# Gate-table construction, routed-value weight staging and cached low-order weight parts: work moved between Vector, Scalar and GpSimd

A Trainium2 kernel in Tile, reviewed for correctness before it was run.

## The reference

~~~python
import jax, jax.numpy as jnp
from jax import lax
import numpy as np
D_MODEL = 1024
BATCH = 1
SEQ = 1024
DEPTH = 1
PLE_DIM = 256
LRU_WIDTH = D_MODEL
LRU_BLOCKS = 8
LRU_BLOCK = LRU_WIDTH // LRU_BLOCKS
CONV_WIDTH = 4
LRU_C = 8.0
GLA_HEADS = 4
GLA_DK = D_MODEL // 2 // GLA_HEADS
GLA_DV = D_MODEL // GLA_HEADS
GLA_GATE_RANK = 16
GLA_TAU = 16.0
GLA_CHUNK = 64
PEER_HEADS = 8
PEER_KEYS = 128
PEER_EXPERTS = PEER_KEYS * PEER_KEYS
PEER_TOPK = 16
PEER_QDIM = 128
PEER_HALF = PEER_QDIM // 2
PEER_TOKEN_BLOCK = 128
DN_ALPHA = (2.0 * DEPTH) ** 0.25
DN_BETA = (8.0 * DEPTH) ** -0.25
LN_EPS = 1e-5
RMS_EPS = 1e-6
IN_SPLITS = (LRU_WIDTH, LRU_WIDTH, GLA_HEADS * GLA_DK, GLA_HEADS * GLA_DK,
             GLA_HEADS * GLA_DV, GLA_HEADS * GLA_DV, GLA_GATE_RANK, D_MODEL, D_MODEL)
IN_WIDTH = sum(IN_SPLITS)
kernel_name = "hawk_gla_peer_deepnorm_hybrid"
def layer_norm(x, g, b):
    xf = x.astype(jnp.float32)
    mu = jnp.mean(xf, axis=-1, keepdims=True)
    var = jnp.mean(jnp.square(xf - mu), axis=-1, keepdims=True)
    return ((xf - mu) * lax.rsqrt(var + LN_EPS) * g.astype(jnp.float32) + b.astype(jnp.float32)).astype(x.dtype)
def causal_depthwise_conv(x, w, b):
    y = lax.conv_general_dilated(
        x, w[:, None, :].astype(x.dtype), window_strides=(1,), padding=[(CONV_WIDTH - 1, 0)],
        dimension_numbers=("NWC", "WIO", "NWC"), feature_group_count=x.shape[-1])
    return y + b.astype(x.dtype)
def rg_lru(u, w_r, b_r, w_i, b_i, lam):
    B, S, W = u.shape
    uf = u.astype(jnp.float32)
    ub = uf.reshape(B, S, LRU_BLOCKS, LRU_BLOCK)
    r = jax.nn.sigmoid(jnp.einsum("bsnc,ncd->bsnd", ub, w_r.astype(jnp.float32)) + b_r.astype(jnp.float32)).reshape(B, S, W)
    i = jax.nn.sigmoid(jnp.einsum("bsnc,ncd->bsnd", ub, w_i.astype(jnp.float32)) + b_i.astype(jnp.float32)).reshape(B, S, W)
    log_a = -LRU_C * r * jax.nn.softplus(-lam.astype(jnp.float32))
    a = jnp.exp(log_a)
    mult = jnp.sqrt(-jnp.expm1(2.0 * log_a))
    inp = mult * (i * uf)
    def combine(c1, c2):
        a1, b1 = c1
        a2, b2 = c2
        return a1 * a2, a2 * b1 + b2
    _, h = lax.associative_scan(combine, (a, inp), axis=1)
    return h
def gla_chunked(q, k, v, log_f):
    B, S, H, _ = q.shape
    n = S // GLA_CHUNK
    def to_chunks(t):
        return t.reshape(B, n, GLA_CHUNK, H, t.shape[-1]).transpose(1, 0, 3, 2, 4)
    qc, kc, vc, gc = to_chunks(q), to_chunks(k), to_chunks(v), to_chunks(log_f)
    causal = jnp.tril(jnp.ones((GLA_CHUNK, GLA_CHUNK), dtype=bool))[:, :, None]
    def step(state, inp):
        q_, k_, v_, g_ = inp
        b = jnp.cumsum(g_, axis=2)
        b_last = b[:, :, -1:, :]
        o_inter = jnp.einsum("bhcd,bhde->bhce", q_ * jnp.exp(b), state)
        diff = b[:, :, :, None, :] - b[:, :, None, :, :]
        decay = jnp.exp(jnp.where(causal, diff, -jnp.inf))
        attn = jnp.einsum("bhid,bhjd,bhijd->bhij", q_, k_, decay)
        o = o_inter + jnp.einsum("bhij,bhje->bhie", attn, v_)
        new_state = (jnp.exp(b_last[:, :, 0, :, None]) * state
                     + jnp.einsum("bhcd,bhce->bhde", k_ * jnp.exp(b_last - b), v_))
        return new_state, o
    state0 = jnp.zeros((B, H, q.shape[-1], v.shape[-1]), jnp.float32)
    _, o = lax.scan(step, state0, (qc, kc, vc, gc))
    return o.transpose(1, 0, 3, 2, 4).reshape(B, S, H, v.shape[-1])
def hybrid_mixer(x, w_in, conv_w, conv_b, lru_wr, lru_br, lru_wi, lru_bi, lru_lambda,
                 gla_wf2, gla_bf, gla_norm_g, w_out):
    B, S, _ = x.shape
    z = x @ w_in
    offs = [int(o) for o in np.cumsum(IN_SPLITS)[:-1]]
    lru_x, lru_y, q, k, v, gla_r, f_low, gate_a, gate_b = jnp.split(z, offs, axis=-1)
    ua = causal_depthwise_conv(lru_x, conv_w, conv_b)
    ha = rg_lru(ua, lru_wr, lru_br, lru_wi, lru_bi, lru_lambda)
    ya = ha.astype(x.dtype) * jax.nn.gelu(lru_y, approximate=False)
    qf = q.astype(jnp.float32).reshape(B, S, GLA_HEADS, GLA_DK) * (GLA_DK ** -0.5)
    kf = k.astype(jnp.float32).reshape(B, S, GLA_HEADS, GLA_DK)
    vf = v.astype(jnp.float32).reshape(B, S, GLA_HEADS, GLA_DV)
    f_logit = f_low.astype(jnp.float32) @ gla_wf2.astype(jnp.float32) + gla_bf.astype(jnp.float32)
    log_f = (jax.nn.log_sigmoid(f_logit) / GLA_TAU).reshape(B, S, GLA_HEADS, GLA_DK)
    o = gla_chunked(qf, kf, vf, log_f)
    o = o * lax.rsqrt(jnp.mean(jnp.square(o), axis=-1, keepdims=True) + RMS_EPS)
    o = o.reshape(B, S, GLA_HEADS * GLA_DV) * gla_norm_g.astype(jnp.float32)
    yb = o.astype(x.dtype) * jax.nn.silu(gla_r)
    m = jax.nn.sigmoid(gate_a) * ya + jax.nn.sigmoid(gate_b) * yb
    return m @ w_out
def peer(x, w_q, sub_keys, u_tab, v_tab):
    B, S, D = x.shape
    T = B * S
    xt = x.reshape(T, D)
    q = (xt @ w_q).astype(jnp.float32).reshape(T, PEER_HEADS, 2, PEER_HALF)
    s = jnp.einsum("thpc,hpkc->thpk", q, sub_keys.astype(jnp.float32))
    top_s, top_i = lax.top_k(s, PEER_TOPK)
    cand_s = (top_s[:, :, 0, :, None] + top_s[:, :, 1, None, :]).reshape(T, PEER_HEADS, PEER_TOPK * PEER_TOPK)
    cand_i = (top_i[:, :, 0, :, None] * PEER_KEYS + top_i[:, :, 1, None, :]).reshape(T, PEER_HEADS, PEER_TOPK * PEER_TOPK)
    best_s, best_pos = lax.top_k(cand_s, PEER_TOPK)
    expert_idx = jnp.take_along_axis(cand_i, best_pos, axis=-1)
    gate = jax.nn.softmax(best_s, axis=-1)
    n_blk = T // PEER_TOKEN_BLOCK
    n_sel = PEER_HEADS * PEER_TOPK
    x_b = xt.reshape(n_blk, PEER_TOKEN_BLOCK, D)
    idx_b = expert_idx.reshape(n_blk, PEER_TOKEN_BLOCK, n_sel)
    gate_b = gate.reshape(n_blk, PEER_TOKEN_BLOCK, n_sel).astype(x.dtype)
    def block(args):
        xb, ib, gb = args
        u = jnp.take(u_tab, ib, axis=0)
        hid = jax.nn.gelu(jnp.einsum("td,ted->te", xb, u), approximate=False)
        vv = jnp.take(v_tab, ib, axis=0)
        return jnp.einsum("te,ted->td", gb * hid, vv)
    out = lax.map(block, (x_b, idx_b, gate_b))
    return out.reshape(B, S, D)
def setup_inputs(seed: int = 0) -> dict:
    key = jax.random.key(seed)
    ks = jax.random.split(key, 24)
    f32 = jnp.float32
    L = DEPTH
    def nrm(k, shape, scale):
        return jax.random.normal(k, shape, f32) * scale
    a_pow = jax.random.uniform(ks[10], (L, LRU_WIDTH), f32, 0.9, 0.999)
    sig = a_pow ** (1.0 / LRU_C)
    lru_lambda = jnp.log(sig) - jnp.log1p(-sig)
    return {
        "x": nrm(ks[0], (BATCH, SEQ, D_MODEL), 1.0),
        "p": nrm(ks[1], (DEPTH, BATCH, SEQ, PLE_DIM), 1.0),
        "w_in": nrm(ks[2], (L, D_MODEL, IN_WIDTH), D_MODEL ** -0.5),
        "conv_w": nrm(ks[3], (L, CONV_WIDTH, LRU_WIDTH), CONV_WIDTH ** -0.5),
        "conv_b": nrm(ks[4], (L, LRU_WIDTH), 0.01),
        "lru_wr": nrm(ks[5], (L, LRU_BLOCKS, LRU_BLOCK, LRU_BLOCK), LRU_BLOCK ** -0.5),
        "lru_br": nrm(ks[6], (L, LRU_BLOCKS, LRU_BLOCK), 0.01),
        "lru_wi": nrm(ks[7], (L, LRU_BLOCKS, LRU_BLOCK, LRU_BLOCK), LRU_BLOCK ** -0.5),
        "lru_bi": nrm(ks[8], (L, LRU_BLOCKS, LRU_BLOCK), 0.01),
        "lru_lambda": lru_lambda,
        "gla_wf2": nrm(ks[9], (L, GLA_GATE_RANK, GLA_HEADS * GLA_DK), GLA_GATE_RANK ** -0.5),
        "gla_bf": nrm(ks[11], (L, GLA_HEADS * GLA_DK), 0.01),
        "gla_norm_g": 1.0 + nrm(ks[12], (L, GLA_HEADS * GLA_DV), 0.02),
        "w_out": nrm(ks[13], (L, D_MODEL, D_MODEL), DN_BETA * D_MODEL ** -0.5),
        "ln1_g": 1.0 + nrm(ks[14], (L, D_MODEL), 0.02),
        "ln1_b": nrm(ks[15], (L, D_MODEL), 0.01),
        "peer_wq": nrm(ks[16], (L, D_MODEL, PEER_HEADS * PEER_QDIM), D_MODEL ** -0.5),
        "peer_subkeys": nrm(ks[17], (L, PEER_HEADS, 2, PEER_KEYS, PEER_HALF), PEER_HALF ** -0.5),
        "peer_u": nrm(ks[18], (L, PEER_EXPERTS, D_MODEL), D_MODEL ** -0.5),
        "peer_v": nrm(ks[19], (L, PEER_EXPERTS, D_MODEL), DN_BETA * PEER_HEADS ** -0.5),
        "ple_gate_w": nrm(ks[20], (L, D_MODEL, D_MODEL), D_MODEL ** -0.5),
        "ple_proj_w": nrm(ks[21], (L, PLE_DIM, D_MODEL), PLE_DIM ** -0.5),
        "ln2_g": 1.0 + nrm(ks[22], (L, D_MODEL), 0.02),
        "ln2_b": nrm(ks[23], (L, D_MODEL), 0.01),
    }
def reference(x, p, w_in, conv_w, conv_b, lru_wr, lru_br, lru_wi, lru_bi, lru_lambda,
              gla_wf2, gla_bf, gla_norm_g, w_out, ln1_g, ln1_b, peer_wq, peer_subkeys,
              peer_u, peer_v, ple_gate_w, ple_proj_w, ln2_g, ln2_b):
    for i in range(DEPTH):
        mix = hybrid_mixer(x, w_in[i], conv_w[i], conv_b[i], lru_wr[i], lru_br[i], lru_wi[i],
                           lru_bi[i], lru_lambda[i], gla_wf2[i], gla_bf[i], gla_norm_g[i], w_out[i])
        x = layer_norm(DN_ALPHA * x + mix, ln1_g[i], ln1_b[i])
        ple = jax.nn.sigmoid(x @ ple_gate_w[i]) * (p[i] @ ple_proj_w[i])
        ffn = peer(x, peer_wq[i], peer_subkeys[i], peer_u[i], peer_v[i])
        x = layer_norm(DN_ALPHA * x + ffn + ple, ln2_g[i], ln2_b[i])
    return x
_first_inputs = setup_inputs
def setup_inputs(seed=0):
    import zlib
    import numpy as np
    out = dict(_first_inputs(seed))
    spreads = {}
    factors = {'conv_b': 4.903,
     'lru_br': 8.0,
     'lru_bi': 8.0,
     'gla_wf2': 2.966,
     'gla_bf': 8.0,
     'gla_norm_g': 8.0,
     'ln1_b': 4.461,
     'ln2_g': 2.822,
     'ln2_b': 5.818}
    for name, (base, spread) in spreads.items():
        noise = np.random.default_rng([zlib.crc32(name.encode()), seed]).standard_normal(out[name].shape)
        drawn = base * np.exp(spread * noise) if base else spread * noise
        out[name] = __import__('jax').numpy.asarray(drawn.astype(out[name].dtype))
    for name, factor in factors.items():
        out[name] = (out[name] * factor).astype(out[name].dtype)
    return out
_drawn_inputs = setup_inputs
def setup_inputs(seed=0):
    import zlib
    import numpy as np
    out = dict(_drawn_inputs(seed))
    spreads = {}
    factors = {'lru_wr': 76.704,
     'lru_br': 200.0,
     'lru_bi': 200.0,
     'gla_bf': 2.781,
     'gla_norm_g': 8.517,
     'ln2_g': 22.429,
     'ln2_b': 22.447,
     'conv_b': 35.016,
     'lru_wi': 31.496,
     'lru_lambda': 37.536,
     'conv_w': 8.0}
    for name, (base, spread) in spreads.items():
        noise = np.random.default_rng([zlib.crc32(name.encode()), seed]).standard_normal(out[name].shape)
        drawn = base * np.exp(spread * noise) if base else spread * noise
        out[name] = __import__('jax').numpy.asarray(drawn.astype(out[name].dtype))
    for name, factor in factors.items():
        out[name] = (out[name] * factor).astype(out[name].dtype)
    return out
~~~

## The kernel before

This version passed the check below.

Parts that the change does not touch are left out, as marked.

~~~python
from contextlib import ExitStack
import concourse.bass as bass
import concourse.tile as tile
from concourse import mybir
from concourse.masks import make_identity
from concourse._compat import with_exitstack
F32 = mybir.dt.float32
F32R = mybir.dt.float32r
BF16 = mybir.dt.bfloat16
I32 = mybir.dt.int32
U32 = mybir.dt.uint32
AF = mybir.ActivationFunctionType
ALU = mybir.AluOpType
AX = mybir.AxisListType
PSUM = bass.MemoryType.PSUM
P = 128
T = 1024
D = 1024
KD = D // P
HT = 512
UT = 256
NH = T // HT
TT = HT // P
HEADS = 8
TOPK = 16
NSEL = HEADS * TOPK
HG = 4
KEYS = 128
ALPHA = 2.0 ** 0.25
LN_EPS = 1e-5
RMS_EPS = 1e-6
NEG = -3.0e38
GT = (0, 1, 6, 7)
DT = (4, 5, 2, 3)
ND = 2
DIRECT = (2, 2)
ROUTE = 100
RATE = (0.8, 0.6, 1.0, 1.2)
V = mybir.EngineType.DVE
PIN = ((), (V,), (), (None,))
LATER = (0, 500, 500, -10000)
ROWS = 7
MORE = 4
KG = 4
RING = 6
LOW = 60
TG = 8
GATES = (2, 1, 4)
ORDER = "GGAGGGGAAAGGAGaaGGGGG"
LEVELS = (1, 2, 4, 8, 16, 32, 64)
@with_exitstack
def kernel_body(ctx: ExitStack, tc: tile.TileContext, a: dict, out: bass.AP, tap=None):
    nc = tc.nc
    const = ctx.enter_context(tc.tile_pool(name="const", bufs=1))
    acts = ctx.enter_context(tc.tile_pool(name="acts", bufs=1))
    peer = ctx.enter_context(tc.tile_pool(name="peer", bufs=1))
    keep = ctx.enter_context(tc.tile_pool(name="keep", bufs=3))
    rt = ctx.enter_context(tc.tile_pool(name="rt", bufs=1))
    small = ctx.enter_context(tc.tile_pool(name="small", bufs=2))
    gath = ctx.enter_context(tc.tile_pool(name="gath", bufs=ROWS))
    ps_f = ctx.enter_context(tc.tile_pool(name="ps_f", bufs=1, space=PSUM))
    dram = ctx.enter_context(tc.tile_pool(name="dram", bufs=1, space=bass.MemoryType.DRAM))
    mctx = ctx.enter_context(ExitStack())
    gla = mctx.enter_context(tc.tile_pool(name="gla", bufs=1))
    wpool = mctx.enter_context(tc.tile_pool(name="wpool", bufs=2))
    mconst = mctx.enter_context(tc.tile_pool(name="mconst", bufs=1))
    late = mctx.enter_context(tc.tile_pool(name="late", bufs=1))
    ps = mctx.enter_context(tc.tile_pool(name="ps", bufs=1, space=PSUM))
    lctx = mctx.enter_context(ExitStack())
    lru = lctx.enter_context(tc.tile_pool(name="lru", bufs=1))
    psg = lctx.enter_context(tc.tile_pool(name="psg", bufs=1, space=PSUM))
    x1_d = dram.tile([T // P, P, D], F32, name="x1_d")
    base_d = dram.tile([T // P, P, D], F32, name="base_d")
    g_d = dram.tile([KEYS // 8, P, HT // 16, 8, 16], F32, name="g_d")
    sc_d = dram.tile([T // P, P, HEADS, 2 * KEYS], F32, name="sc_d")
    xs_d = dram.tile([2, P, KD, (TT - ND) * P], F32, name="xs_d")
    def pz(name):
        return ps.tile([P, 512], F32, name=name, tag="pz", bufs=3)
    ident = const.tile([P, P], F32, name="ident")
    make_identity(nc, ident)
    ones = mconst.tile([P, 1], F32, name="ones")
    nc.vector.memset(ones, 1.0)
    zeros_bf = mconst.tile([P, P], BF16, name="zeros_bf")
    nc.vector.memset(zeros_bf, 0.0)
    def load(name, src, shape):
        t = mconst.tile(shape, F32, name=name)
        nc.sync.dma_start(t, src)
        return t
    def load_x(hf):
        x = []
        for j, t in enumerate(("r", "iu", "c", "gy")):
            raw = lru.tile([P, 2, HT], F32, name="xraw", tag=t)
            nc.sync.dma_start(raw, a["xT"][:, 2 * j:2 * j + 2, hf * HT:(hf + 1) * HT])
            x.append(raw)
        return x
# ... lines 96 to 98 left out
    for n in range(2):
        raw = early[a["w_z"][n].offset] = wpool.tile([P, KD, P], F32, name="raw_zx", tag="wraw")
        nc.sync.dma_start(raw, a["w_z"][n])
    conv_w = load("conv_w", a["conv_w"], [P, 8, 4])
    conv_b = load("conv_b", a["conv_b"], [P, 8])
# ... lines 104 to 109 left out
    def row_bcast(t, src):
        nc.sync.dma_start(t, bass.AP(tensor=src.tensor, offset=src.offset, ap=[[0, P], [1, D]]))
        return t
    iota128 = const.tile([P, P], F32, name="iota128")
    nc.gpsimd.iota(iota128, pattern=[[1, P]], base=0, channel_multiplier=0, allow_small_or_imprecise_dtypes=True)
    iota16 = const.tile([P, TOPK, TOPK * HG], BF16, name="iota16")
    nc.scalar.activation(iota16, iota128[:, :TOPK, None].to_broadcast([P, TOPK, TOPK * HG]), AF.Copy)
    jcol = mconst.tile([P, 1], I32, name="jcol")
    nc.gpsimd.iota(jcol, pattern=[[0, 1]], base=0, channel_multiplier=1)
    j32i = mconst.tile([P, 1], I32, name="j32i")
    nc.vector.tensor_single_scalar(j32i, jcol, 31, op=ALU.bitwise_and)
    irow = mconst.tile([P, 32], I32, name="irow")
    nc.gpsimd.iota(irow, pattern=[[1, 32]], base=0, channel_multiplier=0)
    lmask = mconst.tile([P, 6, 32], F32, name="lmask")
    jsh = mconst.tile([P, 1], I32, name="jsh")
    ish = mconst.tile([P, 32], I32, name="ish")
    jf = mconst.tile([P, 1], F32, name="jf")
    i_f = mconst.tile([P, 32], F32, name="i_f")
    for n, s in enumerate((16, 8, 4, 2, 1)):
# ... lines 129 to 132 left out
        nc.vector.tensor_copy(i_f, ish)
        nc.vector.tensor_scalar(lmask[:, n, :], i_f, jf, 1.0, op0=ALU.subtract, op1=ALU.is_equal)
        nc.vector.tensor_single_scalar(jsh, jsh, 1, op=ALU.bitwise_and)
        nc.vector.tensor_copy(jf, jsh)
        nc.vector.tensor_scalar(jf, jf, 0.0, None, op0=ALU.is_equal)
        nc.vector.tensor_scalar(lmask[:, n, :], lmask[:, n, :], jf, None, op0=ALU.mult)
    nc.vector.tensor_copy(jf, j32i)
    nc.vector.tensor_copy(i_f, irow)
    nc.vector.tensor_scalar(lmask[:, 5, :], i_f, jf, None, op0=ALU.is_equal)
    bmask = mconst.tile([P, 4], F32, name="bmask")
    nc.vector.tensor_single_scalar(jcol, jcol, 5, op=ALU.logical_shift_right)
    nc.vector.tensor_copy(jf, jcol)
    nc.vector.tensor_scalar(bmask, i_f[:, :4], jf, None, op0=ALU.is_equal)
    c4 = mconst.tile([P, 8], F32, name="c4")
    e0 = mconst.tile([P, 8], F32, name="e0")
    e1 = mconst.tile([P, 8], F32, name="e1", tag="jf")
    e2 = mconst.tile([P, 8], F32, name="e2", tag="jsh")
    nc.scalar.activation(e0, lam, AF.Abs)
    nc.scalar.activation(e0, e0, AF.Exp, scale=-1.0)
    nc.vector.tensor_scalar(e1, e0, 2.0, None, op0=ALU.add)
    nc.vector.reciprocal(e1, e1)
# ... lines 154 to 163 left out
    nz = mconst.tile([P, 8], F32, name="nz")
    nc.vector.tensor_scalar(nz, c4, -2.0, None, op0=ALU.mult)
    half = mconst.tile([P, 1], F32, name="half")
    nc.vector.memset(half, 0.5)
    minus1 = mconst.tile([P, 1], F32, name="minus1")
    nc.vector.memset(minus1, -1.0)
    ngla_bf = mconst.tile([P, 4], F32, name="ngla_bf")
    nc.vector.tensor_scalar(ngla_bf, gla_bf, -1.0, None, op0=ALU.mult)
    QK = {}
    for lv in (1, 2, 4, 8, 16):
        QK[lv] = lru.tile([P, UT], F32, name=f"qk{lv}")
        if lv == 1:
            nc.gpsimd.memset(QK[lv], 0.0)
    eps_l = const.tile([P, 32], F32, name="eps_l")[:, 0:1]
    nc.vector.memset(eps_l, LN_EPS)
# ... lines 179 to 204 left out
    def row(name):
        flow["rows"] = flow.get("rows", -1) + 1
        pool = more[0] if more and flow["rows"] % (ROWS + MORE) >= ROWS else gath
        return pool.tile([P, D], F32, name=name, tag="rows")
    def split(h, l, src):
        nc.scalar.activation(h, src, AF.Copy)
        nc.vector.tensor_tensor(l, src, h, op=ALU.subtract)
    def mm3(o, wh, wl, xh, xl, first, last):
        nc.tensor.matmul(o, wh, xh, start=first, stop=False)
        nc.tensor.matmul(o, wh, xl, start=False, stop=False)
        nc.tensor.matmul(o, wl, xh, start=False, stop=last)
    def weights(src, name, shape):
        raw = early.pop(src.offset, None) if name == "zx" else None
        if raw is None:
            raw = wpool.tile(shape, F32, name=f"raw_{name}", tag="wraw")
            nc.sync.dma_start(raw, src)
        h = wpool.tile(shape, F32R, name=f"wh_{name}", tag="wh")
        l = wpool.tile(shape, F32R, name=f"wl_{name}", tag="wl")
        key = (src.tensor.name, src.offset)
        if low.get(key) is not None:
            nc.sync.dma_start(l.bitcast(F32), low[key])
            nc.scalar.activation(h, raw, AF.Copy)
        else:
            split(h, l, raw)
            if key not in low:
                n = len(low)
                low[key] = None
                if n < LOW:
                    low[key] = dram.tile(shape, F32, name=f"low{n}")
                    nc.sync.dma_start(low[key], l.bitcast(F32))
        return h, l
    low = {}
    def matT(src, X, name):
        wh, wl = weights(src, name, [P, KD, P])
# ... lines 239 to 243 left out
    def rows(X):
        return [[x[:, k] for k in range(x.shape[1])] for x in X]
    def mat(src, X, name, kd, done):
        o = [pz(f"p{name}{c}").rearrange("p (c e) -> p c e", c=2) for c in range(TT // 2)]
        n = max(kd // 4, 1)
        kk = kd // n
        W = [weights(src[:, j * kk:(j + 1) * kk], name, [P, kk, 256]) for j in range(n)]
        for c in range(TT):
            ts = slice(c * P, (c + 1) * P)
            for k in range(kd):
                wh, wl = W[k // kk]
# ... lines 255 to 258 left out
    conv_tail = mconst.tile([P, 8, 3], F32, name="conv_tail")
    nc.vector.memset(conv_tail, 0.0)
    h_last = mconst.tile([P, 8], F32, name="h_last")
    nc.vector.memset(h_last, 0.0)
    S = []
    for h in range(4):
        s_t = lru.tile([P, 256], F32, name=f"S{h}")
        nc.vector.memset(s_t, 0.0)
        S.append(s_t)
    def lru_pair(hf, n, X, m):
        zx = lru.tile([P, 2, 3 + HT], F32, name="zx")
        ua = lru.tile([P, 2, HT], F32, name="ua")
        wri = lru.tile([P, 2, 2, P], F32, name="wri")
        nc.sync.dma_start(wri, a["lru_wri"][n:n + 2].rearrange("n p t q -> p n t q"))
        nc.vector.tensor_copy(zx[:, :, :3], conv_tail[:, n:n + 2])
        for i in range(2):
            o = matT(a["w_z"][n + i], X, "zx")
            nc.scalar.activation(zx[:, i, 3:], o, AF.Copy)
            nc.scalar.activation(ua[:, i], o, AF.Identity, bias=conv_b[:, n + i:n + i + 1], scale=conv_w[:, n + i, 3:4])
            for j in (2, 1, 0):
                nc.vector.scalar_tensor_tensor(ua[:, i], zx[:, i, j:j + HT], conv_w[:, n + i, j:j + 1], ua[:, i],
# ... lines 280 to 283 left out
        r = lru.tile([P, 2, HT], F32, name="r")
        iu = lru.tile([P, 2, HT], F32, name="iu")
        for i in range(2):
            for j, (t, b) in enumerate(((r, lru_br), (iu, lru_bi))):
                o = pz(f"pri{j}")
                nc.tensor.matmul(o, wri[:, i, j], ua[:, i], start=True, stop=True)
                sig = nc.scalar.activation(t[:, i], o, AF.Sigmoid, bias=b[:, n + i:n + i + 1]).ins
            pump(1.7)
        nc.vector.tensor_mul(iu, iu, ua)
        c0 = lru.tile([P, 2, HT], F32, name="c0", tag="gy")
        c = lru.tile([P, 2, HT], F32, name="c")
        with tc.issue_after(sig):
            for i in range(2):
                nc.scalar.activation(c0[:, i], r[:, i], AF.Exp, scale=nz[:, n + i:n + i + 1])
                nc.scalar.activation(r[:, i], r[:, i], AF.Tanh, scale=c4[:, n + i:n + i + 1])
        nc.scalar.activation(c0, c0, AF.Identity, bias=half, scale=0.5)
        nc.vector.scalar_tensor_tensor(c, r, 1.0, c0, op0=ALU.add, op1=ALU.mult)
        nc.vector.scalar_tensor_tensor(c, c, 2.0, c0, op0=ALU.subtract, op1=ALU.mult)
        nc.scalar.activation(r, r, AF.Sqrt)
        nc.vector.scalar_tensor_tensor(iu, iu, -2.0, c, op0=ALU.mult, op1=ALU.mult)
        nc.vector.tensor_mul(iu, iu, r)
        nc.scalar.activation(c, c, AF.Identity, bias=minus1, scale=-2.0)
        for i in range(2):
            nc.vector.tensor_tensor_scan(iu[:, i], c[:, i], iu[:, i], h_last[:, n + i:n + i + 1], op0=ALU.mult, op1=ALU.add)
# ... lines 308 to 310 left out
        gy = lru.tile([P, 2, HT], F32, name="gy")
# ... lines 312 to 316 left out
        tg = lru.tile([P, 2, HT], F32, name="tg", tag="gy")
        for i in range(2):
            o = matT(a["w_z"][40 + n + i], X, "ga")
            nc.scalar.activation(tg[:, i], o, AF.Tanh, scale=0.5)
            if i:
                nc.vector.scalar_tensor_tensor(m[:, n:n + 2], tg, 1.0, iu, op0=ALU.add, op1=ALU.mult)
            yield
    def gla_flow(X):
        wh = gla.tile([P, KD, 16], F32R, name="wfh")
        wl = gla.tile([P, KD, 16], F32R, name="wfl_")
        split(wh, wl, wfl)
        wf2 = late.tile([16, 512], F32, name="wf2", tag="tr")
        nc.sync.dma_start(wf2, a["gla_wf2"])
        o = pz("pfl")
        for k in range(KD):
            mm3(o[:16], wh[:, k], wl[:, k], X[0][:, k], X[1][:, k], k == 0, k == KD - 1)
        fl = gla.tile([16, HT], F32, name="fl", tag="q_", bufs=2)
        nc.scalar.activation(fl, o[:16], AF.Copy)
        al = gla.tile([P, 4, HT], F32, name="al")
        t = gla.tile([P, 8, HT], F32, name="tal", tag="m")
        ab, c0 = t[:, :4], t[:, 4:]
        for h in range(4):
            o = pz("pf")
            nc.tensor.matmul(o, wf2[:, h * P:(h + 1) * P], fl, start=True, stop=True)
            nc.scalar.activation(ab[:, h], o, AF.Abs, bias=gla_bf[:, h:h + 1])
            nc.scalar.activation(al[:, h], o, AF.Relu, bias=ngla_bf[:, h:h + 1], scale=-1.0)
        nc.scalar.activation(ab, ab, AF.Exp, scale=-1.0)
        nc.scalar.activation(ab, ab, AF.Ln, bias=1.0)
        nc.vector.tensor_add(al, al, ab)
        nc.scalar.activation(c0, al, AF.Exp, scale=-1.0 / 16.0)
        nc.scalar.activation(al, al, AF.Tanh, scale=-1.0 / 32.0)
        nc.scalar.activation(c0, c0, AF.Identity, bias=half, scale=0.5)
# ... lines 349 to 352 left out
    def rsqrt(o, x):
        t = small.tile(list(x.shape), F32, name="nt")
        b = small.tile(list(x.shape), I32, name="nb")
# ... lines 356 to 361 left out
    def gla_head(hf, h, X, AL, m):
        al = AL[:, h]
        o = matT(a["w_z"][16 + h], X, "zq")
        q_ = gla.tile([P, HT], F32, name="q_", bufs=2)
# ... lines 366 to 368 left out
        k_ = late.tile([P, HT], F32, name="k_", bufs=2)
        nc.scalar.activation(k_, o, AF.Copy)
        yield
        v = gla.tile([P, TT, 256], F32, name="v", bufs=2)
# ... lines 373 to 376 left out
        oT = gla.tile([P, 2, HT], F32, name="oT")
# ... lines 378 to 383 left out
        def silu_gate(e):
            o = matT(a["w_z"][32 + 2 * h + e], X, "gr")
            tr = late.tile([P, HT], F32, name="tr")
# ... lines 387 to 389 left out
        sq = gla.tile([P, 2, HT], F32, name="sq", tag="v", bufs=2)
# ... lines 391 to 395 left out
        rn = gla.tile([P, TT], F32, name="rn")
        ms = gla.tile([P, TT], F32, name="ms")
# ... lines 398 to 409 left out
        for e in range(2):
# ... lines 411 to 415 left out
            tb = late.tile([P, HT], F32, name="tb", tag="tr")
# ... lines 417 to 420 left out
    def gla_unit(hf, h, u, Pd, q, k_, v, oT):
        qs, ks = {}, {}
        Qd = gla.tile([P, UT], F32, name="Qd")
        for s in LEVELS:
# ... lines 425 to 434 left out
            else:
                qo = qs[s] = gla.tile([P, nb, s], F32, name=f"qs{s}")
                ko = ks[s] = gla.tile([P, nb, s], F32, name=f"ks{s}")
# ... lines 438 to 446 left out
        qP = gla.tile([P, UT], F32, name="qP")
# ... lines 448 to 450 left out
        for c in range(UT // P):
            cs = slice(c * P, (c + 1) * P)
            g = u * (UT // P) + c
            pA = psg.tile([P, 320], F32, name="pA")
            A = pA[:, :P]
            B = pA[:, P:].rearrange("p (l i) -> p l i", i=32)
# ... lines 457 to 469 left out
            Bm = gla.tile([P, 6, 32], F32, name="Bm")
            nc.vector.tensor_mul(Bm, B, lmask)
            Dg = gla.tile([P, 32], F32, name="Dg")
            nc.vector.tensor_reduce(Dg, Bm.rearrange("p l i -> p i l"), axis=AX.X, op=ALU.add)
            AT = gla.tile([P, 4, 32], F32, name="AT", bufs=2)
# ... lines 475 to 477 left out
            po = psg.tile([P, 2, P], F32, name="po")
# ... lines 479 to 483 left out
            if hf + 1 < NH or g + 1 < TT:
                pk = psg.tile([P, 384], F32, name="pk")
                nc.tensor.transpose(pk[:, :P], Qd[:, cs], ident)
                kT = gla.tile([P, P], F32, name="kT", bufs=2)
# ... lines 488 to 493 left out
    def act_split(name):
        hl = acts.tile([P, KD, 2, HT], F32R, name=f"{name}hl", tag="act")
        return hl[:, :, 0], hl[:, :, 1]
    def mixer(hf):
        X = act_split("x")
# ... lines 499 to 502 left out
        m = gla.tile([P, KD, HT], F32, name="m")
        L = [lru_pair(hf, 2 * n, X, m) for n in range(4)]
        G = [gla_head(hf, h, X, al, m) for h in range(4)]
# ... lines 506 to 516 left out
    def layer_norm(y, st, g, b, w):
        mv = small.tile([P, 2], F32, name=f"mv{w}")
        nc.vector.bn_aggr(mv, st)
        rs = small.tile([P, 1], F32, name=f"rs{w}")
# ... lines 521 to 524 left out
    def post(hf, m, mixed, scored, block):
        M = act_split("m")
# ... lines 527 to 529 left out
        y = gla.tile([P, TT, D], F32, name="y", tag="m")
# ... lines 531 to 533 left out
        st = gla.tile([P, TT, 4, 6], F32, name="st1", tag="Qd")
# ... lines 535 to 541 left out
        X = act_split("x1")
        ln1_g = row_bcast(gla.tile([P, D], F32, name="ln1_g", tag="v", bufs=2), a["ln1_g"])
        ln1_b = row_bcast(gla.tile([P, D], F32, name="ln1_b", tag="oT"), a["ln1_b"])
# ... lines 545 to 558 left out
        if hf == 0:
            for n, t in enumerate(("zx", "ua")[:(DIRECT[0] + 1) // 2]):
                l = lru.tile([P, 2, 2, 2 * HEADS, TOPK], F32, name=f"list{n}", tag=t)
                for j in range(min(2, DIRECT[0] - 2 * n)):
                    lists[2 * n + j] = l[:, j, 0], l[:, j, 1].bitcast(U32)
        else:
            l = gla.tile([P, DIRECT[1], 2, 2 * HEADS, TOPK], F32, name="list2", tag="al")
            for j in range(DIRECT[1]):
                lists[TT + j] = l[:, j, 0], l[:, j, 1].bitcast(U32)
        def query(h):
            o = matT(a["peer_wq"][h], X, "pq")
            qh = gla.tile([P, HT], F32, name="qh", tag="q_", bufs=2)
# ... lines 571 to 573 left out
        for h in range(HEADS):
# ... lines 575 to 577 left out
            if hf == 0 and h % 6 > 1:
                sc = lru.tile([P, TT, 256], F32, name="sc_st", tag=("r", "iu", "c", "gy")[h % 6 - 2])
            else:
                sc = gla.tile([P, TT, 256], F32, name="sc_st", tag="v", bufs=2)
            subk = gla.tile([P, KEYS], F32, name="subk", tag="kT", bufs=2)
# ... lines 583 to 605 left out
        E = []
        for k in range(2):
            raw = gla.tile([P, HT], F32, name="eraw", tag="q_", bufs=2)
            nc.sync.dma_start(raw, a["pT"][:, k, hf * HT:(hf + 1) * HT])
            E.append(raw)
        Ehl = gla.tile([P, 4, HT], F32R, name="Ehl", tag="al")
# ... lines 612 to 614 left out
        for j in range(4):
# ... lines 616 to 619 left out
            tg = gla.tile([P, TT, 256], F32, name="tge", tag="oT")
# ... lines 621 to 638 left out
    def route(ti, dense, R, lists=None):
        if dense:
            K3 = acts.tile([P, 3, P], F32, name="K3", bufs=3)
            gate = K3[:, 2]
        else:
            gate = keep.tile([P, NSEL], F32, name="gate")
        if lists is None:
            v16 = rt.tile([P, 2 * HEADS, TOPK], F32, name="v16")
            i16 = rt.tile([P, 2 * HEADS, TOPK], U32, name="i16")
            for g in range(HEADS // 2):
                sc = rt.tile([P, 4, KEYS], F32, name="sc")
                nc.sync.dma_start(sc, sc_d[ti, :, 2 * g:2 * g + 2].rearrange("p h (two k) -> p (h two) k", two=2))
                for m in range(4):
                    select16(v16, i16, 4 * g + m, sc[:, m])
# ... lines 653 to 655 left out
        ib = rt.tile([P, 2, TOPK, HEADS], BF16, name="ib")
        nc.vector.tensor_copy(ib.rearrange("p two k h -> p h two k"), i16.rearrange("p (h two) k -> p h two k", two=2))
        v2 = v16.rearrange("p (h two) k -> p h two k", two=2)
        cand = rt.tile([P, HEADS, 80], F32, name="cand", tag="sc")
        nc.vector.tensor_tensor(cand[:, :, 0:16], v2[:, :, 1, :], v2[:, :, 0, 0:1].to_broadcast([P, HEADS, 16]), op=ALU.add)
        nc.vector.tensor_tensor(cand[:, :, 16:72].rearrange("p h (i j) -> p h i j", j=8),
                                v2[:, :, 0, 1:8, None].to_broadcast([P, HEADS, 7, 8]),
                                v2[:, :, 1, None, 0:8].to_broadcast([P, HEADS, 7, 8]), op=ALU.add)
        nc.vector.tensor_tensor(cand[:, :, 72:80], v2[:, :, 0, 8:16], v2[:, :, 1, 0:1].to_broadcast([P, HEADS, 8]), op=ALU.add)
        yield 1.0
        bs = rt.tile([P, HEADS, TOPK], F32, name="bs")
        bp = rt.tile([P, HEADS, TOPK], U32, name="bp")
# ... lines 668 to 675 left out
        rk = rt.tile([P, 2, NSEL], U32, name="rk")
# ... lines 677 to 679 left out
        rkf = rt.tile([P, 2, NSEL], F32, name="rkf")
        nc.vector.tensor_copy(rkf, rk)
        w = rt.tile([P, NSEL], F32, name="w", tag="w2")
        e8 = rt.tile([P, NSEL], F32, name="e8")
        nc.vector.tensor_copy(w, bpf)
        nc.vector.tensor_scalar(w, w, -72.0, 0.0, op0=ALU.add, op1=ALU.max)
        nc.vector.tensor_scalar(e8, rkf[:, 0], 1.0, 8.0, op0=ALU.is_equal, op1=ALU.mult)
        nc.vector.tensor_add(rkf[:, 1], rkf[:, 1], e8)
        nc.vector.tensor_scalar(rkf[:, 0], rkf[:, 0], -1.0, 0.0, op0=ALU.add, op1=ALU.max)
        rb = rt.tile([P, 2, TOPK, HEADS], BF16, name="rb")
# ... lines 690 to 693 left out
        keys = K3[:, :2] if dense else rt.tile([P, 2, NSEL], F32, name="keys", tag="rk")
        B4 = [P, TOPK, TOPK, HG]
        for g in range(HEADS // HG):
            hs = slice(g * HG, (g + 1) * HG)
            for p in range(2):
                eq = rt.tile(B4, BF16, name="eq", tag="sc")
                nc.vector.tensor_tensor(eq, rb[:, p, None, :, hs].to_broadcast(B4),
                                        iota16.rearrange("p i (k h) -> p i k h", h=HG), op=ALU.is_equal)
                nc.vector.tensor_tensor(eq, eq, ib[:, p, :, None, hs].to_broadcast(B4), op=ALU.mult)
                for n in (8, 4, 2):
                    nc.vector.tensor_add(eq[:, :n], eq[:, :n], eq[:, n:2 * n])
                nc.vector.tensor_add(keys[:, p].rearrange("p (h k) -> p k h", k=TOPK)[:, :, hs], eq[:, 0], eq[:, 1])
                yield 2.0
        gv = gate.rearrange("p (h k) -> p h k", h=HEADS)
        nc.vector.tensor_tensor(gv, bs, bs[:, :, 0:1].to_broadcast([P, HEADS, TOPK]), op=ALU.subtract)
        nc.scalar.activation(gv, gv, AF.Exp)
        sm = rt.tile([P, HEADS], F32, name="sm")
        nc.vector.tensor_reduce(sm, gv, axis=AX.X, op=ALU.add)
        nc.vector.reciprocal(sm, sm)
        nc.vector.tensor_tensor(gv, gv, sm[:, :, None].to_broadcast([P, HEADS, TOPK]), op=ALU.mult)
        if dense:
            R[ti] = K3
            return
        idf = rt.tile([P, NSEL], F32, name="idf", tag="e8")
        nc.vector.scalar_tensor_tensor(idf, keys[:, 0], float(KEYS), keys[:, 1], op0=ALU.mult, op1=ALU.add)
        idx = keep.tile([P, NSEL], I32, name="idx")
        nc.vector.tensor_copy(idx, idf)
        o = ps_f.tile([P, D], F32, name="pidx", tag="ffn")
        nc.tensor.transpose(o[:, :P], idf, ident)
        idxT = keep.tile([P, P], I32, name="idxT")
        nc.vector.tensor_copy(idxT, o[:, :P])
# ... lines 725 to 729 left out
    def gather_u(ti, idx, idxT, gate, H):
        x1 = peer.tile([P, D], F32, name="x1g")
        nc.sync.dma_start(x1, x1_d[ti])
        hid = small.tile([P, NSEL], F32, name="hid")
        for s in range(NSEL):
            ug = row("ug")
            nc.gpsimd.indirect_dma_start(out=ug, out_offset=None, in_=a["peer_u"],
                                         in_offset=bass.IndirectOffsetOnAxis(ap=idx[:, s:s + 1], axis=0))
            nc.vector.scalar_tensor_tensor(ug, ug, 1.0, x1, op0=ALU.mult, op1=ALU.mult, accum_out=hid[:, s:s + 1])
# ... lines 739 to 744 left out
    def gather_v(ti, idx, idxT, gate, H):
        ffn = ps_f.tile([P, D], F32, name="ffn")
        nc.tensor.transpose(ffn[:, :P], H[0], ident)
        pw = small.tile([P, P], F32, name="pw")
        nc.scalar.activation(pw, ffn[:, :P], AF.Copy)
        N = 4
        for ph in range(32 // N):
            w32 = peer.tile([P, 4, N, 32], F32, name="w32", bufs=2)
            nc.vector.memset(w32, 0.0)
            for c in range(4):
                dst = w32[:, c].rearrange("p r e -> p (r e)")[:, ph * N:ph * N + (N - 1) * 33 + 1:33]
                nc.vector.tensor_copy(dst, pw[:, 32 * c + ph * N:32 * c + ph * N + N])
            for r in range(N):
                rows_v = []
                for c in range(4):
                    t = 32 * c + ph * N + r
                    vg = row("vg")
                    nc.gpsimd.indirect_dma_start(out=vg, out_offset=None, in_=a["peer_v"],
                                                 in_offset=bass.IndirectOffsetOnAxis(ap=idxT[:, t:t + 1], axis=0))
                    rows_v.append(vg)
                    if c < 3:
                        yield 1.46
                with ExitStack() as side:
                    for n, (e, c) in enumerate((e, c) for e in range(2) for c in (3, 0, 1, 2)):
                        mm = nc.tensor.matmul(ffn[32 * c:32 * c + 32, e * 512:(e + 1) * 512], w32[:, c, r],
                                              rows_v[c][:, e * 512:(e + 1) * 512], start=ph == 0 and r == 0,
                                              stop=ph == 32 // N - 1 and r == N - 1, skip_group_check=True)
                        if n == 0:
                            side.enter_context(tc.issue_after(mm.ins))
# ... lines 774 to 777 left out
        st = small.tile([P, 2, 6], F32, name="st2")
        nc.sync.dma_start(bt, base_d[ti])
        for e in range(2):
            es = slice(e * 512, (e + 1) * 512)
            nc.vector.scalar_tensor_tensor(bt[:, es], bt[:, es], 0.5, ffn[:, es], op0=ALU.mult, op1=ALU.add)
            nc.vector.bn_stats(st[:, e], bt[:, es])
        finish(ti, bt, st, ln2)
    def weave(*its):
        its = list(its)
        while its:
            stuck = True
            for it in list(its):
                x = next(it, None)
# ... lines 791 to 798 left out
    def gathers():
        H = {t: [] for t in GT}
        done = []
        def routes():
            while at[0] < ROUTE:
                yield -1.0
            for t in sorted((t for t in range(T // P) if t % TT >= DIRECT[t // TT]), key=lambda t: (t // TT, t in GT)):
                while t in GT and GT.index(t) > 2 and len(done) < GT.index(t) - 2:
                    yield -1.0
                while flow["scored"] <= t // TT:
                    yield -1.0
                flow["routing"] = True
                yield from route(t, t in DT, R)
                flow["routing"] = False
        at = [0]
        def us():
            for t in GT:
                while t not in R:
                    yield -1.0
                for x in gather_u(t, *R[t], H[t]):
                    at[0] += 1
                    yield x
        def vs():
            for t in GT:
                while not H[t]:
                    yield -1.0
                yield from gather_v(t, *R[t], H[t])
# ... lines 826 to 829 left out
    def finish(ti, bt, st, ln2):
        layer_norm(bt, st, *ln2, 2)
        nc.sync.dma_start(out[ti * P:(ti + 1) * P], bt)
    def dense_gates(n, g_b, gps, iota):
        K3 = R[DT[n]]
        o = gps.tile([P, 4, KEYS], F32, name="pk3", tag="g")
        for j in range(3):
            nc.tensor.transpose(o[:, j], K3[:, j], ident)
        T3 = g_b.tile([P, 3, P], F32, name="T3", bufs=2)
        nc.scalar.activation(T3, o[:, :3], AF.Copy)
        Tb = g_b.tile([P, 2, P], BF16, name="Tb", bufs=2)
        nc.scalar.activation(Tb, o[:, :2], AF.Copy)
        for tb in range(P // 16):
            gs = g_b.tile([P, KEYS, 16], F32, name="gst", tag="g")
            for q in range(16 // TG):
                t0 = tb * 16 + q * TG
                tt = slice(t0, t0 + TG)
                B3 = [P, TG, KEYS]
                one = g_b.tile(B3, BF16, name="one", bufs=2)
                nc.vector.tensor_tensor(one, iota, Tb[:, 0, tt, None].to_broadcast(B3), op=ALU.is_equal)
                oj = g_b.tile(B3, F32, name="oj", bufs=2)
                nc.vector.tensor_tensor(oj, iota, Tb[:, 1, tt, None].to_broadcast(B3), op=ALU.is_equal)
                for r4 in range(TG // 4):
                    o = gps.tile([P, 4, KEYS], F32, name="pg", tag="g")
                    for r in range(4):
                        t = 4 * r4 + r
                        oi = g_b.tile([P, KEYS], F32, name="oi", bufs=6)
                        nc.scalar.activation(oi, one[:, t], AF.Copy, scale=T3[:, 2, t0 + t:t0 + t + 1])
                        nc.tensor.matmul(o[:, r], oj[:, t], oi, start=True, stop=True)
                    q4 = q * TG + 4 * r4
                    nc.scalar.activation(gs[:, :, q4:q4 + 4].rearrange("p i t -> p t i"), o, AF.Copy)
                    pump(0.9)
            nc.sync.dma_start(g_d[:, :, n * P // 16 + tb].rearrange("g j i t -> j g (i t)"),
                              gs.rearrange("p (g i) t -> p g (i t)", i=8))
            yield
    def dense(X):
        with ExitStack() as dctx:
            d_p = dctx.enter_context(tc.tile_pool(name="d_p", bufs=3))
            v_p = dctx.enter_context(tc.tile_pool(name="v_p", bufs=3))
            g_p = dctx.enter_context(tc.tile_pool(name="g_p", bufs=2))
            a_p = dctx.enter_context(tc.tile_pool(name="a_p", bufs=1))
            hps = dctx.enter_context(tc.tile_pool(name="hps", bufs=2, space=PSUM))
            vps = dctx.enter_context(tc.tile_pool(name="vps", bufs=4, space=PSUM))
            acc = [a_p.tile([P, D], F32, name=f"acc{c}") for c in range(TT)]
            st = [a_p.tile([P, 2, 6], F32, name=f"std{c}") for c in range(TT)]
            more.append(dctx.enter_context(tc.tile_pool(name="more", bufs=MORE)))
            NG = KEYS // KG
            def split_d(d_p, src, name, shape):
                raw = d_p.tile(shape, F32, name=f"{name}r")
                nc.sync.dma_start(raw, src)
                h = d_p.tile(shape, F32R, name=f"{name}h")
                l = d_p.tile(shape, F32R, name=f"{name}l")
                split(h, l, raw)
                return h, l
            G = {}
            def load_g(g):
# ... lines 886 to 889 left out
                for q in range(2):
                    t = g_p.tile([P, 16, 8, 16], F32, name="gt", tag="g")
                    nc.sync.dma_start(t, g_d[g, :, 16 * q:16 * q + 16])
                    G[g].append(t)
            def hidden(i):
                o = hps.tile([P, HT], F32, name="ph", tag="h")
# ... lines 896 to 900 left out
                w = d_p.tile([P, HT], F32, name="w", bufs=2)
# ... lines 902 to 905 left out
                wh = d_p.tile([P, HT], F32R, name="wdh", bufs=RING)
                wl = d_p.tile([P, HT], F32R, name="wdl", bufs=RING)
# ... lines 908 to 910 left out
            def value(g, W, e):
                es = slice(e * 512, (e + 1) * 512)
                o = [vps.tile([P, 512], F32, name=f"pv{c}", tag="v") for c in range(TT)]
                turns = [(i,) for i in range(KG)] if g + 1 < NG or e == 0 else [(0,), (1, 2, 3)]
                for n in turns:
                    S = [split_d(v_p, a["peer_v"][(KG * g + i) * P:(KG * g + i + 1) * P, es], "v", [P, 512]) for i in n]
                    for c in range(TT):
                        ts = slice(c * P, (c + 1) * P)
                        for i, (vh, vl) in zip(n, S):
                            mm3(o[c], W[i][0][:, ts], W[i][1][:, ts], vh, vl, i == 0, i == KG - 1)
                    pump(2.6 * len(n))
                for c in range(TT):
                    nc.vector.scalar_tensor_tensor(acc[c][:, es], acc[c][:, es], 0.5 if g == 0 else 1.0, o[c],
# ... lines 924 to 926 left out
            W = [hidden(i) for i in range(KG)]
            for c in range(TT):
                nc.sync.dma_start(acc[c], base_d[DT[c]])
            for g in range(NG):
                value(g, W, 0)
# ... lines 932 to 939 left out
                W = Wn
            if flow["it"] is not None:
                drain(flow["it"])
            ln2 = norm2()
            for c in range(TT):
                finish(DT[c], acc[c], st[c], ln2)
    R = {}
# ... lines 947 to 952 left out
    X = post(0, mixer(0), nothing, start, nothing)
    for n in range(2):
        nc.sync.dma_start(xs_d[n], X[n][:, :, ND * P:].bitcast(F32))
    flow["rate"], flow["phase"] = RATE[1], 1
    m = mixer(1)
    flow["rate"], flow["phase"] = RATE[2], 2
    lctx.close()
    with ExitStack() as gctx:
        g_b = gctx.enter_context(tc.tile_pool(name="g_b", bufs=2))
        gps = gctx.enter_context(tc.tile_pool(name="gps", bufs=3, space=PSUM))
        iota = late.tile([P, TG, KEYS], BF16, name="iota", tag="tr")
        nc.scalar.activation(iota, iota128[:, None, :].to_broadcast([P, TG, KEYS]), AF.Copy)
        def all_gates():
            for n in (*range(ND, TT), *range(ND)):
                while DT[n] not in R:
                    advance()
                yield from dense_gates(n, g_b, gps, iota)
        gates = all_gates()
        def step(n):
# ... lines 972 to 975 left out
        X = post(1, m, *(step(n) for n in GATES))
    mctx.close()
    flow["fixed"] = last_of(V)
    for n in range(2):
        nc.sync.dma_start(X[n][:, :, ND * P:].bitcast(F32), xs_d[n])
    flow["rate"], flow["phase"] = RATE[3], 3
    dense(X)
def layouts(np, i):
    def c(x):
        return np.ascontiguousarray(x)
    def cols(w, n):
        k = w.shape[0] // P
        return c(w.reshape(k, P, n, w.shape[1] // n).transpose(2, 1, 0, 3))
    g = {n: np.asarray(v) for n, v in i.items()}
    w = g["w_in"][0]
# ... lines 991 to 1006 left out
    for n in ("ln1_g", "ln1_b", "ln2_g", "ln2_b"):
        o[n] = c(g[n][0])
    o["subkeys"] = c(g["peer_subkeys"][0].transpose(1, 3, 0, 2).reshape(P, HEADS, KEYS))
    o["pT"] = c(g["p"][0, 0].T.reshape(2, P, T).transpose(1, 0, 2))
    o["uT"] = c(g["peer_u"][0].reshape(KEYS, KEYS, KD, P).transpose(0, 3, 2, 1))
    o["peer_u"] = c(g["peer_u"][0])
    o["peer_v"] = c(g["peer_v"][0])
    return o
def kernel(**inputs):
# ... lines 1016 to 1022 left out
    for name, x in layouts(_np, inputs).items():
        arrays[f"in_{name}_dram"] = x
        args[name] = nc.dram_tensor(f"in_{name}_dram", x.shape, _mybir.dt.from_np(x.dtype), kind="ExternalInput").ap()
    o = nc.dram_tensor("out_0_dram", (T, D), _mybir.dt.float32, kind="ExternalOutput").ap()
    with _tile.TileContext(nc, schedule_with_timeline_sim=True) as tc:
        kernel_body(tc, args, o)
    r = _run(nc, [arrays], core_ids=[0])
    return r.results[0]["out_0_dram"].reshape(1, T, D)
~~~

## The change

The change takes work off the Vector engine and shortens the dense-gate build. One-hot rows are now made in key-major layout, so the bf16 compare runs with unit stride, and the gated one-hots come from a fused compare-and-multiply. The gate matmuls write PSUM in the interleaved order that the gate table needs, so evacuation runs straight through. The block-diagonal weights for the gathered value rows are cleared on GpSimd and filled on ScalarE. Every low-order weight part made by `weights` except the query weights is now kept in DRAM for the second half of the tokens.

~~~diff
--- before.py
+++ after.py
@@ -42,9 +42,9 @@
 ROWS = 7
 MORE = 4
 KG = 4
 RING = 6
-LOW = 60
+OWN = ("pq",)
 TG = 8
 GATES = (2, 1, 4)
 ORDER = "GGAGGGGAAAGGAGaaGGGGG"
 LEVELS = (1, 2, 4, 8, 16, 32, 64)
@@ -225,14 +225,11 @@
             nc.sync.dma_start(l.bitcast(F32), low[key])
             nc.scalar.activation(h, raw, AF.Copy)
         else:
             split(h, l, raw)
-            if key not in low:
-                n = len(low)
-                low[key] = None
-                if n < LOW:
-                    low[key] = dram.tile(shape, F32, name=f"low{n}")
-                    nc.sync.dma_start(low[key], l.bitcast(F32))
+            if name not in OWN and key not in low:
+                low[key] = dram.tile(shape, F32, name=f"low{len(low)}")
+                nc.sync.dma_start(low[key], l.bitcast(F32))
         return h, l
     low = {}
     def matT(src, X, name):
         wh, wl = weights(src, name, [P, KD, P])
@@ -749,12 +746,12 @@
         nc.scalar.activation(pw, ffn[:, :P], AF.Copy)
         N = 4
         for ph in range(32 // N):
             w32 = peer.tile([P, 4, N, 32], F32, name="w32", bufs=2)
-            nc.vector.memset(w32, 0.0)
+            nc.gpsimd.memset(w32, 0.0)
             for c in range(4):
                 dst = w32[:, c].rearrange("p r e -> p (r e)")[:, ph * N:ph * N + (N - 1) * 33 + 1:33]
-                nc.vector.tensor_copy(dst, pw[:, 32 * c + ph * N:32 * c + ph * N + N])
+                nc.scalar.activation(dst, pw[:, 32 * c + ph * N:32 * c + ph * N + N], AF.Copy)
             for r in range(N):
                 rows_v = []
                 for c in range(4):
                     t = 32 * c + ph * N + r
@@ -834,31 +831,31 @@
         K3 = R[DT[n]]
         o = gps.tile([P, 4, KEYS], F32, name="pk3", tag="g")
         for j in range(3):
             nc.tensor.transpose(o[:, j], K3[:, j], ident)
-        T3 = g_b.tile([P, 3, P], F32, name="T3", bufs=2)
-        nc.scalar.activation(T3, o[:, :3], AF.Copy)
-        Tb = g_b.tile([P, 2, P], BF16, name="Tb", bufs=2)
-        nc.scalar.activation(Tb, o[:, :2], AF.Copy)
+        T2 = g_b.tile([P, 2, P], F32, name="T2", bufs=2)
+        nc.scalar.activation(T2, o[:, 0:3:2], AF.Copy)
+        Tb = g_b.tile([P, P], BF16, name="Tb", bufs=2)
+        nc.scalar.activation(Tb, o[:, 1], AF.Copy)
         for tb in range(P // 16):
             gs = g_b.tile([P, KEYS, 16], F32, name="gst", tag="g")
             for q in range(16 // TG):
                 t0 = tb * 16 + q * TG
-                tt = slice(t0, t0 + TG)
-                B3 = [P, TG, KEYS]
-                one = g_b.tile(B3, BF16, name="one", bufs=2)
-                nc.vector.tensor_tensor(one, iota, Tb[:, 0, tt, None].to_broadcast(B3), op=ALU.is_equal)
-                oj = g_b.tile(B3, F32, name="oj", bufs=2)
-                nc.vector.tensor_tensor(oj, iota, Tb[:, 1, tt, None].to_broadcast(B3), op=ALU.is_equal)
+                one = late.tile([P, KEYS, TG], BF16, name="one", tag="k_", bufs=2)
+                nc.vector.tensor_tensor(one, iota, Tb[:, None, t0:t0 + TG].to_broadcast([P, KEYS, TG]), op=ALU.is_equal)
+                oj = g_b.tile([P, TG, KEYS], F32, name="oj", bufs=2)
+                nc.scalar.activation(oj.rearrange("p t k -> p k t"), one, AF.Copy)
+                oi = g_b.tile([P, TG, KEYS], F32, name="oi", bufs=2)
+                for t in range(TG):
+                    nc.vector.tensor_scalar(oi[:, t], iota128, T2[:, 0, t0 + t:t0 + t + 1], T2[:, 1, t0 + t:t0 + t + 1],
+                                            op0=ALU.is_equal, op1=ALU.mult)
                 for r4 in range(TG // 4):
-                    o = gps.tile([P, 4, KEYS], F32, name="pg", tag="g")
+                    o = gps.tile([P, KEYS, 4], F32, name="pg", tag="g")
                     for r in range(4):
                         t = 4 * r4 + r
-                        oi = g_b.tile([P, KEYS], F32, name="oi", bufs=6)
-                        nc.scalar.activation(oi, one[:, t], AF.Copy, scale=T3[:, 2, t0 + t:t0 + t + 1])
-                        nc.tensor.matmul(o[:, r], oj[:, t], oi, start=True, stop=True)
+                        nc.tensor.matmul(o[:, :, r], oj[:, t], oi[:, t], start=True, stop=True)
                     q4 = q * TG + 4 * r4
-                    nc.scalar.activation(gs[:, :, q4:q4 + 4].rearrange("p i t -> p t i"), o, AF.Copy)
+                    nc.scalar.activation(gs[:, :, q4:q4 + 4], o, AF.Copy)
                     pump(0.9)
             nc.sync.dma_start(g_d[:, :, n * P // 16 + tb].rearrange("g j i t -> j g (i t)"),
                               gs.rearrange("p (g i) t -> p g (i t)", i=8))
             yield
@@ -959,10 +956,10 @@
     lctx.close()
     with ExitStack() as gctx:
         g_b = gctx.enter_context(tc.tile_pool(name="g_b", bufs=2))
         gps = gctx.enter_context(tc.tile_pool(name="gps", bufs=3, space=PSUM))
-        iota = late.tile([P, TG, KEYS], BF16, name="iota", tag="tr")
-        nc.scalar.activation(iota, iota128[:, None, :].to_broadcast([P, TG, KEYS]), AF.Copy)
+        iota = late.tile([P, KEYS, TG], BF16, name="iota", tag="tr")
+        nc.scalar.activation(iota, iota128[:, :, None].to_broadcast([P, KEYS, TG]), AF.Copy)
         def all_gates():
             for n in (*range(ND, TT), *range(ND)):
                 while DT[n] not in R:
                     advance()
~~~

## The check

The check is the build for the chip, then a run in the instruction-level simulator with its race detector on. The run must end, and the outputs must be finite and agree with the reference within bounds. The ways it can end:

A. it passes
B. a data race: two accesses to the same memory (SBUF, PSUM or DRAM) that nothing orders, a PSUM bank conflict among them
C. a semaphore race: a wait that different increments can meet, or an increment or clear that is not ordered with a wait and can change what the wait sees
D. deadlock or hang: instructions wait on each other for ever, whether the build finds the cycle, the simulator stops, or the run times out
E. NaN or inf turns up in an output or on the way
F. wrong values: finite, but they differ from the reference by more than the check allows
G. a read of memory that was never written or still holds another tile's data, or an access out of bounds
H. the build refuses the kernel: no space, an operand or instruction that the hardware rules do not allow, or a check of the builder such as low-precision accumulation
I. the chip stops the program with an error

## The review, before the run

**Interleaved PSUM output (least trusted).** `o = gps.tile([P, KEYS, 4], F32, ...)` is 128·4·4 = 2048 B, exactly one bank. `o[:, :, r]` starts at 4r bytes, steps 16 bytes, and its last element starts at 127·16 + 4r ≤ 2044, so it stays in the bank.
- All four matmuls use `start=True, stop=True`. Each start clears the written bits of the whole bank but leaves the data, as the Trainium skill's PSUM page states, and nothing accumulates afterwards. The old `o[:, r]` form did the same.
- The four column sets are disjoint and cover the bank before ScalarE reads it. The remaining risk is a builder rule on strided matmul outputs, but the same PSUM page treats such outputs as legal and merely slow.

**Index roles.** K3 holds key 0, key 1 and gate.
- `o[:, 0:3:2]` selects 0 and 2, so `T2[:, 0]` is the i key and `T2[:, 1]` the gate. `Tb` is the j key.
- `oj` (from `Tb`) is stationary and `oi` is moving, so the output is [j, i], as before.
- `gs[:, :, q4:q4 + 4]` and `o` are both [P, KEYS, 4]. Contents and DMA layout of `gs` are unchanged.
- Slot 3 of `pk3` is never written and never read.

**Shapes and values.**
- `one` is [P, KEYS, TG]. `iota` broadcasts along the last dim and `Tb[:, None, t0:t0+TG]` along the middle one, so they agree.
- `oj.rearrange("p t k -> p k t")` matches `one` in shape and transposes on the write.
- Keys are integers up to 127, exact in bf16 and fp32, so both `is_equal` tests are exact.
- The two `tensor_scalar` pointers are both fp32 [P, 1] columns of `T2`, as the shared-dtype rule requires.

**SBUF space.** `g_b` before: T3 3072 + Tb 1024 + one 4096 + oj 8192 + oi 3072 + gst 16384 = 35840 B. After: T2 2048 + Tb 512 + oj 8192 + oi 8192 + gst 16384 = 35328 B, so it shrinks.
- `one` moves to `late` under tag `k_`. It needs 128·8·2 = 2048 B, the size of `k_` ([P, 512] fp32), with the same `bufs=2`.
- The `k_` heads finish in `mixer(1)`, and `late` stays open until `mctx.close()`, after all gates. `iota` keeps its 2048 B in tag `tr`.

**Slot reuse.** `one` is freed by the ScalarE copy into `oj`. `oj` and `oi` are freed by their eight matmuls. `pg` is freed by its evacuation copy. Each wait points to earlier traced work, so no slot cycle appears.

**`w32`.** GpSimd clears it, ScalarE writes the diagonal, and TensorE reads it. Tile orders all three from overlapping accesses.
- The destination is at 32k + (ph·4 + k), so row k, column ph·4 + k, as before. Off-diagonal zeros come from the full memset.
- GpSimd does not touch PSUM. `pw` and `w32` are both in SBUF.
- Deadlock: the memset for block ph waits for the matmuls of block ph−2. Those need gathers issued earlier in program order, so the Pool queue cannot wait on its own future. Any existing `issue_after` edges on Vector simply cease to cover these instructions.

**`low` cache.** The right side of `low[key] = dram.tile(... name=f"low{len(low)}")` is evaluated first, and each store adds one key, so names stay unique.
- `query` passes `"pq"`, so those keys never enter `low`, and `low.get(key)` sends them through `split` in both halves.
- Other keys are written in half 0 and read in half 1 through tracked DRAM tiles, the path the first 60 already used.
- At most 512 KiB is added per newly cached part, small against HBM. The stored bits are the same fp32 low part.

**Numerics.** The gate product and the fp32 matmul are unchanged, and bf16 holds only 0 and 1 or small integers.

A 93%, B 1%, C 0.5%, D 1.5%, E 0.5%, F 1%, G 0.5%, H 2%, I 0%.

Forecast: A

## The result

The version passed the check. It also gave the right result on a Trainium2 chip.

## Why

**Evidence.** The version before passed, and the version after passed and was also right on the chip. No run leaves a part out, so the reasons below rest on the code.

**Interleaved gate matmuls.** `o = gps.tile([P, KEYS, 4], F32, ...)` fills 128·4·4 = 2048 B, one bank. `o[:, :, r]` ends with the word at byte 127·16 + 4r, at most 2044. Each matmul has `start=True, stop=True`, so each starts a new group in the same bank. That clears written bits and not data (the Trainium skill, PSUM page), and nothing accumulates afterwards. The old `o[:, r]` form relied on the same property. Splitting one column set over two matmuls, with the second accumulating, would have lost partial sums whenever another `start` came between them. With eight tokens in place of four, the tile would have been 4096 B and each output would have spanned two banks.

**Which slot holds what.** `K3` holds key 0, key 1 and gate. `o[:, 0:3:2]` takes key 0 and gate, and `Tb` takes `o[:, 1]`. So `oj` still carries key 1 on the output partitions and `oi` carries the one-hot of key 0 times the gate. A slice `0:2` would have multiplied by key 1 in place of the gate, with finite wrong values. The old `one` times scale and the new `is_equal` then `mult` both give the gate or zero.

**Exact equality.** Key 0 used to be compared after rounding to bf16. It is now compared in fp32: `iota128` against `T2[:, 0, ...]`. A transposed key off by one last bit would now match nothing. The pass in the check and the right result on the chip are consistent with exact transposes of these small integers. No run isolates this point.

**Layouts.** `one` is [P, KEYS, TG], and `oj.rearrange("p t k -> p k t")` gives the copy the same shape while storing token-major. `gs[:, :, q4:q4 + 4]` and `o` then agree without a rearrange. Dropping the rearrange on `oj`, or keeping the old one on `gs`, would have failed on shape or mixed tokens with keys.

**Shared slots.** `one` borrows tag `k_` of `late` at 128·8·2 = 2048 B, equal to the 512 fp32 of `k_`, with `bufs=2` on both. The last heads that use `k_` are traced in `mixer(1)`, before the gates, and `late` stays open until `mctx.close()`. Placing `one` in a pool closed by `lctx.close()` would have broken this.

**`w32` on three engines.** GpSimd clears it, ScalarE fills the diagonal and TensorE reads it. Tile orders them through the tile's recorded accesses. With `bufs=2`, the memset of block ph waits for the matmuls of block ph − 2. Those matmuls, and the gathers that feed them, are traced before that memset, so the wait points backwards.

**The `low` cache.** `low{len(low)}` is evaluated before the key is inserted, and entries are never removed, so names are unique. The stored bits are those of `l`, read back by `low[key]`. `matT(a["peer_wq"][h], X, "pq")` passes the name in `OWN`, so those parts are split again in the second half. A key without `src.offset` would have returned another block's low part.

**Not settled.** Lines around `pump`, `advance` and `last_of(V)` are left out, so the effect of moving `w32` work off Vector on scheduling edges cannot be read here. No timing is shown, so whether the change is faster is not known.

## On a chip

The chip gave the right result for this version, so what a simulator pass alone would leave open about values, such as fp32 transposes exact enough for `is_equal` on key 0, held in that run. Speed remains open: the Trainium skill's PSUM page says that non-contiguous access patterns slow matmuls significantly, which bears on `o[:, :, r]`, and no timing is shown.

## The review in hindsight

The forecast was right. The deciding step was the bank count for `o = gps.tile([P, KEYS, 4], F32, ...)`, together with the remark that nothing accumulates after each `start=True`. The slot-role check on `o[:, 0:3:2]` closed a likely source of wrong values.

One step was thinner than it looked: "Keys are integers up to 127, exact in bf16 and fp32, so both `is_equal` tests are exact." This covers representation only. It assumed without checking that the TensorE transpose returns each key bit for bit. The old code rounded both keys to bf16 before comparing, while the new code compares key 0 unrounded against `iota128`. The lines `nc.scalar.activation(T2, o[:, 0:3:2], AF.Copy)` and the old `Tb` copy of `o[:, :2]` show that lost rounding.

The scheduling edges on Vector were waved through with "simply cease to cover these instructions", although the code that builds them is left out. The result does not contradict it.

## What to carry to other kernels

When several single-shot matmuls share a PSUM bank in interleaved columns, check that the tile fits the bank, that the columns are disjoint, and that no group accumulates after another group's start flag. When a compare moves from a rounded dtype to a wider one, check that the value arrives exact and is not merely representable. When a tile borrows another tag, compare bytes and `bufs`, and check that the earlier users release the slots before it needs them and that the pool stays open past its last use.
